# A change to a kernel

A Trainium2 kernel in raw Bass. Each change is traced through the code before it is run; then its result is given, and at the end why.

## The inputs

From the reference program:

~~~python
D_MODEL = 1024
BATCH = 1
SEQ = 256
DEPTH = 2
HEAD_DIM = 64
ATTN_SCALE = HEAD_DIM ** -0.5
SWA_HEADS = D_MODEL // 128
SWA_KV_HEADS = SWA_HEADS // 4
SWA_GROUP = SWA_HEADS // SWA_KV_HEADS
SWA_WINDOW = 128
SWA_BLOCK = 128
SC_WIDTH = D_MODEL // 2
SC_KSIZE = 3
MOBA_HEADS = D_MODEL // 128
MOBA_BLOCK = 256
MOBA_TOPK = 3
MOBA_QCHUNK = 32
N_ALIBI_HEADS = SWA_HEADS + MOBA_HEADS
FFN_HIDDEN = -(-8 * D_MODEL // (3 * 256)) * 256
ALPHA = (2 * DEPTH) ** 0.25
BETA = (8 * DEPTH) ** -0.25
LN_EPS = 1e-5
A_Q = SWA_HEADS * HEAD_DIM
A_KV = SWA_KV_HEADS * HEAD_DIM
C_QKV = MOBA_HEADS * HEAD_DIM
PROJ_SIZES = (A_Q, A_KV, A_KV,
              SC_WIDTH, SC_WIDTH, SC_WIDTH,
              C_QKV, C_QKV, C_QKV,
              D_MODEL, D_MODEL, D_MODEL)
PROJ_SPLITS = tuple(int(s) for s in np.cumsum(PROJ_SIZES)[:-1])
PROJ_WIDTH = int(sum(PROJ_SIZES))
CTX_LEN = 256
GRID_W = 64
EPS = 1e-6
HALF = 0.5
D_FF = 2816
N_ADA = 9
CONV_CH = 384
CONV_K = 31
N_HEADS = 8
def setup_inputs(seed=0):
    out = dict(first_inputs(seed))
    for name, value in second_inputs(seed + 1).items():
        if name != "x":
            out[name + "_2"] = value
    return out
def setup_inputs(seed=0):
    import zlib
    import numpy as np
    out = dict(_drawn_inputs(seed))
    spreads = {}
    factors = {'attn_sinks': 8.0,
     'ctx_2': 4.66,
     'g_ffn1_2': 8.0,
     'g_mix_2': 8.0,
     'b_dw_2': 32.433,
     'ln_g_conv_2': 46.503,
     'ln_b_conv_2': 51.507,
     'b_pw_conv_2': 32.049,
     'g_qnorm_2': 8.0,
     'w_uq_2': 2.749,
     'g_kvnorm_2': 8.0,
     'b_fourier_2': 31.445,
     'b_bgate_2': 24.105,
     'g_ffn2_2': 8.0,
     'g_final_2': 7.764}
    for name, (base, spread) in spreads.items():
        noise = np.random.default_rng([zlib.crc32(name.encode()), seed]).standard_normal(out[name].shape)
        drawn = base * np.exp(spread * noise) if base else spread * noise
        out[name] = jnp.asarray(drawn.astype(out[name].dtype))
    for name, factor in factors.items():
        out[name] = (out[name] * factor).astype(out[name].dtype)
    return out
~~~

## The kernel

This version passes the check below. Parts that the changes do not touch are left out, as marked.

~~~python
from contextlib import ExitStack
import numpy as np
import concourse.bass as bass
from concourse import mybir
ALU = mybir.AluOpType
ACT = mybir.ActivationFunctionType
F32 = mybir.dt.float32
F32R = mybir.dt.float32r
AX_X = mybir.AxisListType.X
P = 128
L = 2
D = 1024
DT = D // P
S = 256
QT = S // P
HD = 64
H = 8
FF = 2816
# ... lines 19 to 26 stand in the diff
SLOTS = 4
AHEAD = 3
SLOT = 8 * P
NADA = 9
CT = 3
# ... lines 32 to 34 left out
QK = HD + ROPE
QLT, KVT = 3, 2
# ... lines 37 to 63 left out
class Plan:
    def __init__(self):
        self.start, self.count, self.kt, self.offset = {}, {}, [], []
        at = 0
# ... lines 68 to 74 left out
        self.ada, at, loads = {}, 0, [0] * 4
# ... lines 76 to 86 left out
    def freed(self, u):
        return u // SLOTS
class Tally:
    def __init__(self, eng, sem):
        self.eng, self.sem, self.n, self.per, self.it = eng, sem, 0, 0, 0
    def add(self, ins, k=1):
        ins.then_inc(self.sem, k)
        self.n += k
        return ins
    def wait(self, k=0):
        self.n += k
        self.eng.wait_ge(self.sem, self.n + self.per * self.it)
    def enter(self, it, per):
        self.it, self.per, self.at = it, per, self.n
# ... lines 101 to 111 left out
        for t, per in tallies:
            t.enter(i, per)
        body(i)
        for t, _ in tallies:
            t.leave(iters)
def columns(parts):
    out, at = {}, 0
    for name, n in parts:
        out[name] = (at, n)
        at += n
    return out, at
PAR1, NPAR1 = columns([("ln1_g", L * DT), ("ln1_b", L * DT), ("ln2_g", L * DT), ("ln2_b", L * DT),
                       ("conv_w", L * 3 * 4), ("sinks", L * H * QT)])
PAR2, NPAR2 = columns([("g_ffn1", L * DT), ("g_mix", L * DT), ("g_ffn2", L * DT), ("w_dw", L * TAPS * CT),
                       ("b_dw", L * CT), ("ln_g", L * CT), ("ln_b", L * CT), ("b_pw", L * DT),
# ... lines 127 to 133 stand in the diff
    plan = Plan()
    U = plan.start
    T2 = 2 * S
    with ExitStack() as ctx:
        def sem(name):
            return ctx.enter_context(nc.semaphore(name))
        def sb(where, name, shape, dt=F32):
            return where.enter_context(nc.sbuf_tensor(name, shape, dt))
# ... lines 142 to 152 left out
        small = sb(ctx, "small", [P, 5, H * QT])
        smallc = sb(ctx, "smallc", [P, 3, H * QT])
        ident, ones = cst0[:, 0:P], cst0[:, P:2 * P]
        ln_eps, rms_eps = cst0[:, 2 * P:2 * P + 1], cst0[:, 2 * P + 1:2 * P + 2]
        one = ExitStack()
        gates = sb(one, "gates", [P, 24, S])
        qa = sb(one, "qa", [P, 4, S])
        ka = sb(one, "ka", [P, S])
        va = sb(one, "va", [P, QT, P])
        qc = sb(one, "qc", [P, 4, S])
        kc = sb(one, "kc", [P, 4, S])
        vc = sb(one, "vc", [P, QT, 4 * P])
        bbb = sb(one, "bbb", [P, 12, S])
        x1 = sb(one, "x1", [P, DT, S])
        x1hi = sb(one, "x1hi", [P, DT, S], F32R)
        x1lo = sb(one, "x1lo", [P, DT, S], F32R)
        y1hi = sb(one, "y1hi", [P, 12, S], F32R)
        y1lo = sb(one, "y1lo", [P, 12, S], F32R)
        lg = sb(one, "lg", [P, 2 * H, S])
# ... lines 172 to 182 stand in the diff
        yhi = sb(two, "yhi", [P, 9, T2], F32R)
        ylo = sb(two, "ylo", [P, 9, T2], F32R)
        big1 = sb(two, "big1", [P, DT, T2])
        big2 = sb(two, "big2", [P, DT, T2])
# ... lines 187 to 208 left out
        banks = [ctx.enter_context(nc.psum_tensor(f"bank{b}", [P, 512], F32)) for b in range(SLOTS)]
        aux = ctx.enter_context(nc.psum_tensor("aux", [P, 4, 512], F32))
        banks += [aux[:, b, :] for b in range(4)]
        def p1(name, l, n):
            at, _ = PAR1[name]
            return par1[:, at + l * n:at + (l + 1) * n]
        def p2(name, l, n):
            at, _ = PAR2[name]
# ... lines 217 to 223 stand in the diff
        s_low = sem("unit_low_ready")
        s_used = sem("unit_used")
        s_free = [sem(f"bank_read{s}") for s in range(SLOTS)]
        s_ada_land = [sem(f"ada_landed{s}") for s in range(4)]
# ... lines 228 to 230 left out
        s_const = sem("constants_landed")
# ... lines 232 to 238 left out
        s_sread = sem("scores_read")
        s_prob = sem("probs_ready")
        s_outv = sem("out_ready")
        s_aval = sem("act_value_ready")
        s_mid = sem("first_block_out")
        s_ahi = sem("act_high_ready")
        s_sq = sem("squares_ready")
        s_nsq = sem("norm_squares_ready")
        s_aop = sem("act_operand_ready")
        s_pt = sem("turned_probs_ready")
        s_stat = sem("sum_ready")
        s_mean = sem("token_value_ready")
# ... lines 251 to 256 stand in the diff
        s_csq = sem("conv_squares_ready")
        s_cdev = sem("conv_deviation_ready")
        s_cmean = sem("conv_mean_ready")
        s_cvar = sem("conv_variance_ready")
# ... lines 261 to 268 left out
        def after(u):
            return s_free[u % SLOTS], plan.freed(u) + 1
# ... lines 271 to 274 left out
        def _(sp):
            def load(u, it=0, per=0):
# ... lines 277 to 283 left out
                sp.dma_start(raw[:, u % SLOTS, 0:n], src.rearrange("(p n) -> p n", p=P)).then_inc(s_land[u % SLOTS], 16)
            def run(u0, n, per):
                iters = n // per
                if iters > 1:
                    with sp.Fori(0, iters - 1) as i:
                        for j in range(per):
                            load(u0 + j, i, per)
                for u in range(u0 + max(iters - 1, 0) * per, u0 + n):
                    load(u)
            load(0)
            load(1)
            sp.dma_start(x1[:, :, :], xT.rearrange("p (t s) -> p t s", t=DT)).then_inc(s_x, 16)
            for u in range(2, SLOTS):
                load(u)
# ... lines 298 to 311 stand in the diff
            for m in range(DT):
                sp.wait_ge(s_outv, m + 1)
                sp.dma_start(out[:, m * S:(m + 1) * S], big1[:, m, S:T2]).then_inc(s_out, 16)
            sp.wait_ge(s_out, 16 * DT)
        @block.gpsimd
        def _(pool):
            free = {"up00": ("merge0", 23), "up10": ("merge1", 23), "fup100": ("down12", 7),
                    "fup200": ("bout0", 0), "fup110": ("fdown202", 7)}
            pool.wait_ge(s_used, SLOTS)
            pool.dma_start(cs[:, :, :], c_d.rearrange("p (s d) -> p s d", s=2)).then_inc(s_c, 16)
            for name, (first, per, _, _) in plan.ada.items():
                if name in free:
                    stage, j = free[name]
                    pool.wait_ge(*after(U[stage] + j))
                if name == "fup100":
                    pool.wait_ge(s_mid, DT)
                def load(r, i):
                    n = P * D
                    at = (first + r) * n
                    src = w_ada[at:at + n] if i is None else w_ada[bass.ds(per * n * i + at, n)]
                    to = ring(name)[r]
# ... lines 333 to 343 left out
        def _(act):
            val, stat, turned, head = (Tally(act, s) for s in (s_val, s_stat, s_turned, s_head))
            sc = nc.scalar
            def high(u, it=0, per=0):
                if u >= plan.units:
                    return
                act.wait_ge(s_land[u % SLOTS], 16 * (u // SLOTS + 1) + 16 * (per // SLOTS) * it)
                if u >= SLOTS:
                    act.wait_ge(s_used, u - SLOTS + 1 + per * it)
                n = plan.kt[u] * P
                sc.copy(whi[:, u % SLOTS, 0:n], raw[:, u % SLOTS, 0:n]).then_inc(s_high, 1)
            def stream(u0, n, per, evac, tallies=()):
                iters = n // per
                def body(i):
                    for j in range(per):
                        evac(j, i)
                        high(u0 + j + AHEAD, i, per)
                repeat(act, iters - 1, body, tallies)
                for j in range(per):
                    evac(j, iters - 1)
                    high(u0 + n - per + j + AHEAD)
            def done(u0, j, i, per):
# ... lines 366 to 371 stand in the diff
            high(1)
            act.wait_ge(s_x, 16)
            for m in range(DT):
# ... lines 375 to 399 stand in the diff
                def evac(j, i):
                    k = j // 2
                    if j % 2 == 0:
                        done(u0, j, i, 4)
                        sc.activation(sg(k)[:, c0:c1], bank(u0, j)[:, c0:c1], ACT.Silu).then_inc(read(u0, j), 1)
                    else:
                        act.wait_ge(*after_at(u0, j, i, 4))
                        sc.copy(ht[:, 2 * i + k, c0:c1], hid(k)[:, c0:c1]).then_inc(s_ahi, 1)
                stream(u0, plan.count[f"{stage}{c}"], 4, evac)
            def norm1(g, b, last):
                sc.preload_act_table(ACT.Sqrt)
                for m in range(0, DT, 2):
                    val.wait(1)
                    sc.activation(lg[:, m:m + 2, :], x1[:, m:m + 2, :], ACT.Square).then_inc(s_nsq, 1)
                stat.wait(1)
                sc.activation(tok[:, 1, 0:QT], aux[:, 0:QT, 0], ACT.Sqrt, bias=ln_eps, scale=1.0 / D).then_inc(s_aval, 1)
                for m in range(DT):
# ... lines 417 to 419 left out
                    if last:
                        sc.activation(h[:, m, S:T2], lg[:, m, :], ACT.Identity, bias=bm, scale=gm).then_inc(s_mid, 1)
                    else:
                        sc.activation(x1hi[:, m, :], lg[:, m, :], ACT.Identity, bias=bm, scale=gm)
                        sc.activation(x1[:, m, :], lg[:, m, :], ACT.Identity, bias=bm, scale=gm).then_inc(s_ahi, 1)
            for l in range(L):
# ... lines 426 to 428 left out
                for j in range(18):
                    high(u0 + j + AHEAD)
                    done(u0, j, 0, 0)
                    if j == 5:
                        sc.copy(va[:, :, :], bank(u0, j)[:, 0:S].rearrange("p (t c) -> p t c", t=QT)
                                ).then_inc(read(u0, j), 1)
                    elif j >= 14:
                        t, first = j % 2, j - j % 2
                        sc.copy(vc[:, t, (first - 14) * P:(first - 12) * P],
                                bank(u0, first)[:, t * S:(t + 1) * S]).then_inc(read(u0, first + 1 - t), 1)
# ... lines 439 to 470 stand in the diff
                for c, n in enumerate(CHUNKS):
                    hidden(f"up{l}", c, 0, S, lambda k: lg[:, k, :], lambda k: lg[:, 2 + k, :], y1hi)
                    stream(U[f"down{l}{c}"], 8, 4, lambda j, i: None)
                norm1(p1("ln2_g", l, DT), p1("ln2_b", l, DT), l == L - 1)
            act.wait_ge(s_mid, DT)
            def square(m, c0, u0):
                if u0:
                    act.wait_ge(*after(u0 + m))
# ... lines 479 to 484 left out
            def norm2(l, which, c0, ready):
# ... lines 486 to 489 left out
                sc.activation(tok[:, 1, c0 // P:4], aux[:, c0 // P:4, 0], ACT.Sqrt, bias=rms_eps,
                              scale=1.0 / D).then_inc(s_aval, 1)
                if which is None:
                    return
                for m in range(DT):
                    val.wait(1)
                    for s in range(c0 // S, 2):
                        cols = slice(s * S, (s + 1) * S)
                        ins = sc.activation(uhi[:, m, cols], big1[:, m, cols], ACT.Identity,
                                            bias=mods(l, 3 * which)[:, m, s:s + 1])
# ... lines 500 to 507 left out
            def attention2(l, s):
# ... lines 509 to 511 left out
                def exp(n):
                    val.wait(1)
                    sc.activation(pp[:, n % 2, 0:nk], score_bank[n % 3][:, 0:nk], ACT.Exp, bias=small[:, 1, n:n + 1],
                                  scale=QK ** -0.5, accum_out=small[:, 2, n:n + 1]).then_inc(s_aval, 1)
# ... lines 516 to 638 left out
        def _(dve):
# ... lines 640 to 642 left out
            def low(u, it=0, per=0):
                if u >= plan.units:
                    return
                dve.wait_ge(s_high, u + 1 + per * it)
                n = plan.kt[u] * P
                ve.tensor_tensor(wlo[:, u % SLOTS, 0:n], raw[:, u % SLOTS, 0:n],
                                 whi[:, u % SLOTS, 0:n].bitcast(F32), ALU.subtract).then_inc(s_low, 1)
            def stream(u0, n, per, evac, tallies=()):
                iters = n // per
                def body(i):
                    for j in range(per):
                        evac(j, i)
                        low(u0 + j + AHEAD, i, per)
                repeat(dve, iters - 1, body, tallies)
                for j in range(per):
                    evac(j, iters - 1)
                    low(u0 + n - per + j + AHEAD)
            def done(u0, j, i, per):
                dve.wait_ge(s_used, u0 + j + per * i + 1)
            def bank(u0, j):
                return banks[(u0 + j) % SLOTS]
            def read(u0, j):
                return s_free[(u0 + j) % SLOTS]
            def rest(dst, src, hi):
                ve.tensor_tensor(dst, src, hi.bitcast(F32), ALU.subtract).then_inc(s_split, 1)
            def chained(ins):
                step.add(ins)
                step.wait()
            nothing = lambda j, i: None
# ... lines 672 to 678 left out
            def ada(name, j, i):
                first, per, loads, before = plan.ada[name]
                for o in range(2 * per):
# ... lines 682 to 686 left out
                    if o == 0 and not (isinstance(i, int) and before + i == 0):
                        dve.wait_ge(s_ada_mod, i + before)
                    if not (isinstance(i, int) and first + o + i == 0):
                        dve.wait_ge(s_ada_sum, 2 * per * i + (2 * first + o))
                    out_ = waste2 if name[0] == "f" else waste1
                    ve.tensor_tensor_reduce(out_, ring(name)[r],
                                            cs[:, s, :].rearrange("p (a b) -> p a b", a=out_.shape[1]), 1.0, 0.0,
                                            ALU.mult, ALU.add, sums[:, o:o + 1]).then_inc(s_ada_sum, 1)
                if j == 3:
                    dve.wait_ge(s_ada_sum, 2 * per * i + 2 * (first + per))
                    ve.tensor_tensor(
                        mod[:, :, :, :].rearrange("p l t s -> p (l t) s")[:, bass.ds(per * i + first, per), :],
# ... lines 699 to 741 stand in the diff
                    step.add(ve.tensor_tensor(bbb[:, 0:4, :], bbb[:, 0:4, :], bbb[:, 8:12, :], ALU.mult))
                elif part < 4:
                    w = p1("conv_w", l, 12)
                    step.wait()
                    k, d = 3 - part, part - 1
                    for j in range(4):
                        wk = w[:, 4 * k + j:4 * k + j + 1]
                        if d == 0:
                            ins = ve.tensor_scalar(bbb[:, 8 + j, :], bbb[:, j, :], wk, None, ALU.mult)
                        else:
                            ins = ve.scalar_tensor_tensor(bbb[:, 8 + j, d:S], bbb[:, j, 0:S - d], wk,
                                                          bbb[:, 8 + j, d:S], ALU.mult, ALU.add)
                        step.add(ins)
                elif part == 4:
                    step.wait()
                    ve.tensor_tensor(bbb[:, 8:12, :], bbb[:, 8:12, :], bbb[:, 4:8, :], ALU.mult).then_inc(s_val, 1)
                else:
                    ahi.wait(1)
                    rest(y1lo[:, 4:8, :], bbb[:, 8:12, :], y1hi[:, 4:8, :])
# ... lines 761 to 800 left out
            def residual1(u0, first, last=True):
                def evac(j, i):
                    done(u0, j, i, 4)
                    m = 4 * i + j
                    if first:
                        ins = ve.scalar_tensor_tensor(x1[:, m, :], x1[:, m, :], ALPHA, bank(u0, j)[:, 0:S],
                                                      ALU.mult, ALU.add)
                    else:
                        ins = ve.tensor_tensor(x1[:, m, :], x1[:, m, :], bank(u0, j)[:, 0:S], ALU.add)
                    ins.then_inc(read(u0, j), 1)
                    if last and m:
                        dve.wait_ge(*after(u0 + m))
                        if m > 1:
                            step.wait()
                        ins = ve.tensor_tensor(xsum, x1[:, 0, :] if m == 1 else xsum, x1[:, m, :], ALU.add)
                        if m < DT - 1:
                            step.add(ins)
                        else:
                            ins.then_inc(s_dop, 1)
                stream(u0, 8, 4, evac)
# ... lines 821 to 851 stand in the diff
                    if br == 2:
                        dve.wait_ge(*after_at(u0, j, i, 12))
                        mg = lg[:, 3 + (j // 3) % 2, :]
                        chained(ve.tensor_tensor(lg[:, 0, :], lg[:, 0, :], lg[:, 1, :], ALU.add))
                        ve.tensor_tensor(mg, lg[:, 0, :], lg[:, 2, :], ALU.add).then_inc(s_val, 1)
                        ahi.wait(1)
# ... lines 858 to 866 left out
            def norm2(l, which, c0):
# ... lines 868 to 887 left out
                for m in range(DT + 2):
                    if m < DT:
                        for s, cols in halves:
                            ins = ve.scalar_tensor_tensor(big1[:, m, cols], h[:, m, cols], scl[:, which, m, s:s + 1],
# ... lines 892 to 1105 left out
        def _(pe):
            te = nc.tensor
            split, sq, dop, aop, prob, pt = (Tally(pe, s) for s in (s_split, s_sq, s_dop, s_aop, s_prob, s_pt))
            def two_units(u, hi, lo, c0, c1, late=8):
# ... lines 1110 to 1114 left out
                def products(v, k):
                    w, s, out_ = slice(k * P, (k + 1) * P), v % SLOTS, banks[v % SLOTS][:, c0:c1]
# ... lines 1117 to 1122 left out
                for k in range(n - late):
                    split.wait(1)
# ... lines 1125 to 1128 left out
                for k in range(max(n - late, 0), n):
                    split.wait(1)
                    products(u, k)
                    products(u + 1, k)
            def by_token(src, t0, t1):
                dop.wait(1)
                for t in range(t0, t1):
                    ins = te.matmul(banks[4 + t][:, 0:1], src[:, t * P:(t + 1) * P], ones[:, 0:1],
                                    start=True, stop=True)
                ins.then_inc(s_stat, 1)
# ... lines 1139 to 1150 stand in the diff
                    te.matmul(out_, whi[:, u % SLOTS, w], lo(k)[:, c0:c1], start=False, stop=False)
                    ins = te.matmul(out_, wlo[:, u % SLOTS, w], hi(k)[:, c0:c1], start=False,
                                    stop=k == plan.kt[u] - 1)
                ins.then_inc(s_used, 1)
            def units_v(u, n, hi, lo, tt):
                for v in range(u, u + n):
                    pe.wait_ge(s_low, v + 1)
                    pe.wait_ge(s_free[v % SLOTS], plan.freed(v))
                s = slice(u % SLOTS, u % SLOTS + n)
                assert s.stop <= SLOTS
                for t in range(tt):
                    at = t * n * P
                    out_ = banks[(u + at // 512) % SLOTS][:, at % 512:at % 512 + n * P]
# ... lines 1164 to 1171 left out
            def stream(u0, n, per, hi, lo, c0, c1, ready=False, late=8):
                iters = n // per
                first = 0
                if ready:
                    two_units(u0, lambda k: hi(0, k), lambda k: lo(0, k), c0, c1, late)
                    for j in range(2, per):
                        unit(u0, j, 0, 0, lambda k: hi(j, k), lambda k: lo(j, k), c0, c1)
                    first = 1
                def body(i):
                    for j in range(per):
                        unit(u0 + first * per, j, i, per, lambda k: hi(j, k), lambda k: lo(j, k), c0, c1)
# ... lines 1183 to 1224 stand in the diff
                spread(banks[7][:, 0:S], rs1)
            for l in range(L):
                u0 = U[f"qkv{l}"]
                hi_, lo_ = (lambda k: x1hi[:, k, :]), (lambda k: x1lo[:, k, :])
                two_units(u0, hi_, lo_, 0, S)
                for j in range(2, 18):
                    if j == 5:
                        units_v(u0 + j, 1, hi_, lo_, QT)
                    elif j >= 14:
                        if j % 2 == 0:
# ... lines 1235 to 1253 stand in the diff
                norm1()
                for c, n in enumerate(CHUNKS):
                    stream(U[f"up{l}{c}"], 2 * n, 4, x1h, x1l, 0, S, ready=c == 0)
                    stream(U[f"down{l}{c}"], 8, 4, tile(y1hi), tile(y1lo), 0, S, ready=True, late=1)
# ... lines 1258 to 1268 left out
            def attention2(l, s):
# ... lines 1270 to 1272 left out
                def scores(n):
                    hh, qt = n // QT, n % QT
# ... lines 1275 to 1279 left out
                def turn_(n):
                    prob.wait(1)
                    for k in range(nk // P):
                        ins = te.transpose(banks[6 + n % 2][:, k * P:(k + 1) * P], pp[:, n % 2, k * P:(k + 1) * P], ident)
                    ins.then_inc(s_turned, 1)
                def outputs(n):
                    pt.wait(1)
                    hh, qt = n // QT, n % QT
                    if n % 4 == 0 and n >= 8:
                        split.wait(1)
                    r = slice(HD * (hh % 2), HD * (hh % 2) + HD)
                    for k in range(nk // P):
                        ins = te.matmul(banks[hh // 2 % 2][r, qt * P:(qt + 1) * P], vt[:, k, hh * HD:(hh + 1) * HD],
                                        pp[:, 2 + n % 2, k * P:(k + 1) * P], start=k == 0, stop=k == nk // P - 1)
                    if n % 4 == 3:
                        ins.then_inc(s_head, 1)
# ... lines 1296 to 1387 left out
def tiles(w, cols=P):
# ... lines 1389 to 1393 left out
def weight_stream(a):
    out = []
    for l in range(L):
# ... lines 1397 to 1399 left out
        br = [tiles(a[f"w_branch_{x}"][l]) for x in "abc"]
# ... lines 1401 to 1403 left out
    for l in range(L):
        for f in "12":
            if f == "2":
# ... lines 1407 to 1415 left out
                br = [tiles(a[x][l]) for x in ("w_pw_conv_2", "w_o_mla_2", "w_fourier_2")]
# ... lines 1417 to 1427 left out
def constants():
    c0 = np.zeros((P, NCST0), np.float32)
    c0[:, 0:P] = np.eye(P)
    c0[:, P:2 * P] = 1.0
    c0[:, 2 * P], c0[:, 2 * P + 1] = LN_EPS, EPS
# ... lines 1433 to 1441 stand in the diff
    ar, ac = (t // 64)[:, None] * inv, (t % 64)[:, None] * inv
    ang = np.concatenate([ar, ar, ac, ac], 1).T
    sign = np.where(np.arange(ROPE) % ax < ax // 2, -1.0, 1.0)[:, None]
    c2 = np.zeros((P, NCST2), np.float32)
# ... lines 1446 to 1452 left out
def layouts(a):
# ... lines 1454 to 1456 left out
    sinks = np.broadcast_to(a["attn_sinks"].reshape(1, L, H, 1), (P, L, H, QT)).reshape(P, -1)
# ... lines 1458 to 1462 left out
    c0, c1, c2, dft = constants()
# ... lines 1464 to 1480 left out
~~~

## The check

Each version is built for the chip and then run in the instruction-level simulator with its race detector on. The run must end, and the outputs must be finite and agree with the reference within bounds. A version can fail by a data race, a semaphore race, a deadlock, NaN or inf, wrong values, a read of memory that it has not written, or a refusal by the build. The simulator fills memory that was never written with NaN and refuses most reads of bytes that still belong to an earlier tile. The race detector takes semaphore waits and drains, with what follows from them, as order. Queue order serves between TensorE's matmuls and transposes, except in the row-tile case below; on another engine it does not order a compute instruction's write after an earlier compute instruction's read, whatever the distance. It also counts as data races, when nothing orders them, two engines on one PSUM bank and 32-partition quadrant, reads included; two matmuls from different row tiles of one tiling mode into one bank and quadrant; and two Pool instructions in which different Q7 cores both read or both write the same 16 partitions, the cores being counted from each operand's start partition. A wait on an engine's compute instruction covers its earlier compute instructions. Most reads of SBUF or PSUM bytes last written under another tensor's name are refused, padding included.

## Change 1, to the kernel above

~~~diff
--- before.py
+++ after.py
@@ -19,8 +19,12 @@
 FT = FF // P
 CHUNKS = [8, 8, FT - 16]
 ALPHA = (2 * L) ** 0.25
-CONV_AT = 2
-SCORES_AT = [8, 10, 12, 14, 16, 18, 20, 22]
+BESIDE_UNITS = 36
+GROUP = 4
+GROUP_AT = [0, 7, 14, 21]
+CONV_AT = {12: 0, 13: 1, 19: 2, 20: 3, 26: 4, 28: 5}
+CONV_HIGH_AT = 27
+TRI = 3 * P
 LN_AT = [6, 8]
 LN_EPS = 1e-5
 EPS = 1e-6
@@ -127,7 +131,7 @@
                        ("g_qnorm", L * QLT), ("g_kvnorm", L * KVT), ("b_four", L * DT),
                        ("b_bgate", L * 3 * DT), ("g_final", DT), ("b_ada", L * NADA * DT)])
 CST0, NCST0 = columns([("ident", P), ("ones", P), ("eps", 2)])
-CST1, NCST1 = columns([("dist_a", QT * S), ("dist_c", QT * S)])
+CST1, NCST1 = columns([("dist_a", TRI), ("dist_c", TRI)])
 CST2, NCST2 = columns([("cos", S), ("sin", S)])
 DFT, NDFT = columns([("chan", 2 * P), ("tok", QT * 2 * S)])
 def program(nc, xT, ctxT, w_stream, w_ada, c_d, par1_d, par2_d, cst0_d, cst1_d, cst2_d, dft_d, out):
@@ -172,11 +176,9 @@
         pt1 = sb(one, "pt1", [P, 2, QT * S])
         par1 = sb(one, "par1", [P, NPAR1])
         cst1 = sb(one, "cst1", [P, NCST1])
+        peak = sb(one, "peak", [P, 2 * H, 3])
         one.close()
-        with ExitStack() as place:
-            sb(place, "lgc_ahead", [P, 24 * S + 4 * S + S + QT * P + 2 * 4 * S + QT * 4 * P + 12 * S + DT * S])
-            lgc = sb(place, "lgc", [P, 2 * H, S])
-        logits = {"a": lg, "c": lgc}
+        logits = lg[:, :, :].rearrange("p a b -> p (a b)")
         two = ExitStack()
         uhi = sb(two, "uhi", [P, DT, T2], F32R)
         ulo = sb(two, "ulo", [P, DT, T2], F32R)
@@ -217,7 +219,14 @@
             return par2[:, at + l * n:at + (l + 1) * n]
         def mods(l, n):
             return mod[:, l, n * DT:(n + 1) * DT, :]
-        dist = {k: cst1[:, CST1[f"dist_{k}"][0]:CST1[f"dist_{k}"][0] + QT * S] for k in "ac"}
+        dist = {k: cst1[:, CST1[f"dist_{k}"][0]:CST1[f"dist_{k}"][0] + TRI] for k in "ac"}
+        def kind_of(g):
+            return "ac"[g // 2], small if g < 2 else smallc
+        def logit_cols(g, k):
+            at = (GROUP * (g % 2) + k) * 2 * S
+            return slice(at, at + TRI)
+        def in_group(i, first, n=GROUP):
+            return [(g, i - at - first) for g, at in enumerate(GROUP_AT) if 0 <= i - at - first < n]
         cos, sin = cst2[HD:QK, 0:S], cst2[HD:QK, S:2 * S]
         s_land = [sem(f"unit_landed{s}") for s in range(SLOTS)]
         s_high = sem("unit_high_ready")
@@ -251,6 +260,7 @@
         s_score = sem("scores_ready")
         s_turned = sem("probs_turned")
         s_head = sem("heads_ready")
+        s_gate = sem("gates_ready")
         s_conv = sem("convolved")
         s_centred = sem("conv_centred")
         s_scaled = sem("conv_scaled")
@@ -298,14 +308,16 @@
             for name, n in plan.count.items():
                 per = 12 if name.startswith("bm") else SLOTS
                 first = SLOTS if U[name] == 0 else 0
-                run(U[name] + first, n - first, per)
                 if name == "qkv0":
+                    run(U[name] + first, 6, per)
+                    first += 6
                     sp.dma_start(par1[:, :], par1_d).then_inc(s_const, 16)
                     sp.dma_start(cst0[:, :], cst0_d).then_inc(s_const, 16)
                     sp.dma_start(cst1[:, :], cst1_d).then_inc(s_const, 16)
                     sp.dma_start(cst2[:, :], cst2_d).then_inc(s_const, 16)
                     sp.dma_start(par2[:, :], par2_d).then_inc(s_const, 16)
                     sp.dma_start(h[:, :, 0:S], ctxT.rearrange("p (t s) -> p t s", t=DT)).then_inc(s_const, 16)
+                run(U[name] + first, n - first, per)
                 if name.startswith("mix"):
                     sp.wait_ge(s_used, U[name] + 1)
                     sp.dma_start(dft[:, 0:NDFT], dft_d).then_inc(s_dft, 16)
@@ -366,6 +378,8 @@
                 act.wait_ge(s_used, u0 + j + per * i + 1)
             def bank(u0, j):
                 return banks[(u0 + j) % SLOTS]
+            def pair(u0, j):
+                return banks[(u0 + j) % 2]
             def read(u0, j):
                 return s_free[(u0 + j) % SLOTS]
             high(0)
@@ -375,25 +389,35 @@
                 sc.copy(x1hi[:, m, :], x1[:, m, :]).then_inc(s_ahi, 1)
             for u in range(2, AHEAD):
                 high(u)
-            def exp1(kind, h0):
-                sm = small if kind == "a" else smallc
-                lo = logits[kind]
-                val.wait(1)
-                for n in range(QT * h0, QT * (h0 + 4)):
-                    sc.activation(lo[:, n, :], lo[:, n, :], ACT.Exp, bias=sm[:, 1, n:n + 1],
-                                  scale=HD ** -0.5, accum_out=sm[:, 2, n:n + 1]).then_inc(s_aval, 1)
-                if kind == "a" and h0:
-                    sc.activation(small[:, 3, :], small[:, 4, :], ACT.Exp).then_inc(s_aval, 1)
-            def outputs1(y0):
-                for n in range(H + 1):
-                    if n < H:
-                        turned.wait(1)
-                        b = banks[6 + n % 2]
-                        sc.copy(pt1[:, n % 2, 0:S], b[:, 0:S])
-                        sc.copy(pt1[:, n % 2, S + P:2 * S], b[:, S + P:2 * S]).then_inc(s_pt, 1)
-                    if n >= 1 and n % 2 == 0:
-                        head.wait(1)
-                        sc.copy(y1hi[:, y0 + n // 2 - 1, :], banks[n // 2 - 1][:, 0:S]).then_inc(s_ahi, 1)
+            def exp1(g, k):
+                kind, sm = kind_of(g)
+                if k == 0:
+                    val.wait(1)
+                at, n = logit_cols(g, k).start, QT * (GROUP * (g % 2) + k)
+                for qt, cols in enumerate((slice(at, at + P), slice(at + P, at + TRI))):
+                    sc.activation(logits[:, cols], logits[:, cols], ACT.Exp, bias=sm[:, 1, n + qt:n + qt + 1],
+                                  scale=HD ** -0.5, accum_out=sm[:, 2, n + qt:n + qt + 1]).then_inc(s_aval, 1)
+                if kind == "a" and k == GROUP - 1:
+                    r = slice(n + QT - QT * GROUP, n + QT)
+                    sc.activation(small[:, 3, r], small[:, 4, r], ACT.Exp).then_inc(s_aval, 1)
+            def turned1(k):
+                turned.wait(1)
+                sc.copy(pt1[:, k % 2, 0:TRI], banks[6 + k % 2][:, 0:TRI]).then_inc(s_pt, 1)
+            def high1(g, half):
+                head.wait(1)
+                j = 2 * (g % 2) + half
+                sc.copy(y1hi[:, (0, 8)[g // 2] + j, :], banks[2 + half][:, 0:S]).then_inc(s_ahi, 1)
+            def attend1(i):
+                for g, k in in_group(i, 10):
+                    turned1(k)
+                for first, half in ((13, 0), (15, 1)):
+                    for g, _ in in_group(i, first, 1):
+                        high1(g, half)
+                if i == CONV_HIGH_AT:
+                    val.wait(1)
+                    sc.copy(y1hi[:, 4:8, :], bbb[:, 8:12, :]).then_inc(s_ahi, 1)
+                for g, k in in_group(i, 5):
+                    exp1(g, k)
             def hidden(stage, c, c0, c1, sg, hid, ht):
                 u0 = U[f"{stage}{c}"]
                 sc.preload_act_table(ACT.Silu)
@@ -439,32 +463,30 @@
                     else:
                         sc.copy(dst[j], bank(u0, j)[:, 0:S]).then_inc(read(u0, j), 1)
                 u1 = U[f"bbb{l}"]
-                def evac_b(j, i):
-                    done(u1, j, i, 4)
-                    sc.copy(bbb[:, 4 * i + j, :], bank(u1, j)[:, 0:S]).then_inc(read(u1, j), 1)
-                stream(u1, 12, 4, evac_b)
-                u2 = U[f"gate{l}"]
                 if l == 0:
                     act.wait_ge(s_const, 6 * 16)
                     act.wait_ge(s_c, 16)
                     sc.activation(cs[:, :, :], cs[:, :, :], ACT.Silu).then_inc(s_aval, 1)
-                for j in range(24):
-                    high(u2 + j + AHEAD)
-                    done(u2, j, 0, 0)
-                    sc.activation(gates[:, j, :], bank(u2, j)[:, 0:S], ACT.Sigmoid).then_inc(read(u2, j), 1)
-                    if j == CONV_AT + 10:
-                        val.wait(1)
-                        sc.copy(y1hi[:, 4:8, :], bbb[:, 8:12, :]).then_inc(s_ahi, 1)
                 sc.preload_act_table(ACT.Exp)
-                for kind in "ac":
-                    exp1(kind, 0)
-                    exp1(kind, 4)
-                outputs1(0)
-                outputs1(8)
+                for i in range(BESIDE_UNITS):
+                    high(u1 + i + AHEAD)
+                    done(u1, i, 0, 0)
+                    to = bbb[:, i, :] if i < 12 else gates[:, i - 12, :]
+                    sc.copy(to, pair(u1, i)[:, 0:S]).then_inc(read(u1, i), 1)
+                    attend1(i)
+                attend1(BESIDE_UNITS)
+                sc.preload_act_table(ACT.Sigmoid)
+                def gate_rows(i):
+                    for br in range(3):
+                        t = slice(br * DT + 4 * i, br * DT + 4 * i + 4)
+                        sc.activation(gates[:, t, :], gates[:, t, :], ACT.Sigmoid).then_inc(s_gate, 1)
+                gate_rows(0)
                 def evac_m(j, i):
                     if j % 3 == 2:
                         val.wait(1)
                         sc.copy(x1hi[:, 4 * i + j // 3, :], lg[:, 3 + (j // 3) % 2, :]).then_inc(s_ahi, 1)
+                    if j == 5 and isinstance(i, int) and i == 0:
+                        gate_rows(1)
                 stream(U[f"merge{l}"], 24, 12, evac_m, [(val, 4)])
                 stream(U[f"out{l}"], 8, 4, lambda j, i: None)
                 norm1(p1("ln1_g", l, DT), p1("ln1_b", l, DT), False)
@@ -699,43 +721,65 @@
                         sums[:, 0:2 * per].rearrange("p (t s) -> p t s", s=2),
                         par2[:, bass.ds(per * i + (first + PAR2["b_ada"][0]), per)].unsqueeze(2)
                         .to_broadcast([P, per, 2]), ALU.add).then_inc(s_ada_mod, 1)
-            def logits1(kind, hh):
-                sm, lo = (small if kind == "a" else smallc), logits[kind]
+            def logits1(l, g, k):
+                kind, sm = kind_of(g)
+                hh = GROUP * (g % 2) + k
                 score.wait(1)
+                if g >= 2:
+                    dve.wait_ge(s_turned, 2 * H * l + GROUP * (g - 2) + k + 1)
                 slope = SLOPES[hh if kind == "a" else H + hh]
-                chained(ve.scalar_tensor_tensor(
-                    lo[:, 2 * hh:2 * hh + 2, :], dist[kind].rearrange("p (t s) -> p t s", t=2), -slope * HD ** 0.5,
-                    banks[4 + hh % 2][:, :].rearrange("p (t s) -> p t s", t=2), ALU.mult, ALU.add))
-                ve.tensor_reduce(sm[:, 0, 2 * hh:2 * hh + 2], lo[:, 2 * hh:2 * hh + 2, :], AX_X,
+                cols = logit_cols(g, k)
+                chained(ve.scalar_tensor_tensor(logits[:, cols], dist[kind], -slope * HD ** 0.5,
+                                                banks[4 + hh % 2][:, 0:TRI], ALU.mult, ALU.add))
+                ve.tensor_reduce(peak[:, GROUP * g + k, :], logits[:, cols].rearrange("p (b c) -> p b c", b=3), AX_X,
                                  ALU.max).then_inc(s_sread, 1)
-            def biases1(kind, l, h0):
-                sread[0] += 4
-                dve.wait_ge(s_sread, sread[0])
-                r = slice(QT * h0, QT * (h0 + 4))
+            def biases1(l, g):
+                kind, sm = kind_of(g)
+                dve.wait_ge(s_sread, 2 * H * l + GROUP * (g + 1))
+                r = slice(QT * GROUP * (g % 2), QT * GROUP * (g % 2 + 1))
+                top = sm[:, 0, r].rearrange("p (h q) -> p h q", q=QT)
+                pk = peak[:, GROUP * g:GROUP * (g + 1), :]
                 if kind == "a":
                     sinks = p1("sinks", l, H * QT)[:, r]
-                    chained(ve.tensor_scalar(small[:, 3, r], sinks, HD ** 0.5, None, ALU.mult))
+                    step.add(ve.tensor_scalar(small[:, 3, r], sinks, HD ** 0.5, None, ALU.mult))
+                step.add(ve.tensor_scalar(top[:, :, 0], pk[:, :, 0], 1.0, None, ALU.mult))
+                chained(ve.tensor_tensor(top[:, :, 1], pk[:, :, 1], pk[:, :, 2], ALU.max))
+                if kind == "a":
                     chained(ve.tensor_tensor(small[:, 0, r], small[:, 0, r], small[:, 3, r], ALU.max))
                     chained(ve.tensor_scalar(small[:, 1, r], small[:, 0, r], -HD ** -0.5, None, ALU.mult))
                     ve.tensor_tensor(small[:, 4, r], sinks, small[:, 1, r], ALU.add).then_inc(s_val, 1)
                 else:
                     ve.tensor_scalar(smallc[:, 1, r], smallc[:, 0, r], -HD ** -0.5, None, ALU.mult).then_inc(s_val, 1)
-            def scale1(kind):
-                sm, lo = (small if kind == "a" else smallc), logits[kind]
-                aval.wait(H * QT)
-                if kind == "a":
-                    aval.wait(1)
-                    chained(ve.tensor_tensor(small[:, 2, :], small[:, 2, :], small[:, 3, :], ALU.add))
-                chained(ve.reciprocal(sm[:, 2, :], sm[:, 2, :]))
-                for hh in range(H):
-                    for n in (2 * hh, 2 * hh + 1):
-                        ins = ve.tensor_scalar(lo[:, n, :], lo[:, n, :], sm[:, 2, n:n + 1], None, ALU.mult)
-                    ins.then_inc(s_prob, 1)
-            def outputs1(y0):
-                for j in range(H // 2):
-                    ahi.wait(1)
-                    rest(y1lo[:, y0 + j, :], banks[j][:, 0:S], y1hi[:, y0 + j, :])
-            sread = [0]
+            def scale1(g, k):
+                kind, sm = kind_of(g)
+                if k == 0:
+                    r = slice(QT * GROUP * (g % 2), QT * GROUP * (g % 2 + 1))
+                    aval.wait(QT * GROUP)
+                    if kind == "a":
+                        aval.wait(1)
+                        chained(ve.tensor_tensor(small[:, 2, r], small[:, 2, r], small[:, 3, r], ALU.add))
+                    chained(ve.reciprocal(sm[:, 2, r], sm[:, 2, r]))
+                at, n = logit_cols(g, k).start, QT * (GROUP * (g % 2) + k)
+                for qt, cols in enumerate((slice(at, at + P), slice(at + P, at + TRI))):
+                    ins = ve.tensor_scalar(logits[:, cols], logits[:, cols], sm[:, 2, n + qt:n + qt + 1], None, ALU.mult)
+                ins.then_inc(s_prob, 1)
+            def low1(g, half):
+                ahi.wait(1)
+                j = 2 * (g % 2) + half
+                t = (0, 8)[g // 2] + j
+                rest(y1lo[:, t, :], banks[2 + half][:, 0:S], y1hi[:, t, :])
+            def attend1(l, i):
+                for g, k in in_group(i, 9):
+                    scale1(g, k)
+                for g, k in in_group(i, 0):
+                    logits1(l, g, k)
+                for g, _ in in_group(i, 4, 1):
+                    biases1(l, g)
+                for first, half in ((13, 0), (15, 1)):
+                    for g, _ in in_group(i, first, 1):
+                        low1(g, half)
+                if i in CONV_AT:
+                    short_conv(l, CONV_AT[i])
             def short_conv(l, part):
                 if part == 0:
                     dve.wait_ge(*after(U[f"bbb{l}"] + 11))
@@ -821,31 +865,18 @@
             for l in range(L):
                 for u in range(U[f"qkv{l}"], U[f"qkv{l}"] + 18):
                     low(u + AHEAD)
-                stream(U[f"bbb{l}"], 12, 4, nothing)
                 if l == 0:
                     dve.wait_ge(s_const, 6 * 16)
                     aval.wait(1)
-                for j in range(24):
-                    low(U[f"gate{l}"] + j + AHEAD)
-                    if j in range(CONV_AT, CONV_AT + 10, 2):
-                        short_conv(l, (j - CONV_AT) // 2)
-                    if j == CONV_AT + 11:
-                        short_conv(l, 5)
-                    if j in SCORES_AT:
-                        logits1("a", SCORES_AT.index(j))
-                biases1("a", l, 0)
-                biases1("a", l, 4)
-                for h0 in (0, 4):
-                    for hh in range(h0, h0 + 4):
-                        logits1("c", hh)
-                    biases1("c", l, h0)
-                scale1("a")
-                scale1("c")
-                outputs1(0)
-                outputs1(8)
+                for i in range(BESIDE_UNITS):
+                    low(U[f"bbb{l}"] + i + AHEAD)
+                    attend1(l, i)
+                attend1(l, BESIDE_UNITS)
                 u0 = U[f"merge{l}"]
                 def evac_m(j, i):
                     br, m = j % 3, 4 * i + j // 3
+                    if j < 3:
+                        dve.wait_ge(s_gate, 6 * l + 3 * i + j + 1)
                     done(u0, j, i, 12)
                     ve.tensor_tensor(lg[:, br, :], gates[:, br * DT + m, :], bank(u0, j)[:, 0:S],
                                      ALU.mult).then_inc(read(u0, j), 1)
@@ -1139,12 +1170,14 @@
             def spread(bank_, diagonal):
                 dop.wait(1)
                 te.matmul(bank_, ones, diagonal, start=True, stop=True).then_inc(s_mean, 1)
-            def unit(u0, j, i, per, hi, lo, c0, c1):
+            def unit(u0, j, i, per, hi, lo, c0, c1, paired=False):
                 u = u0 + j
                 pe.wait_ge(s_low, u + 1 + per * i)
-                if plan.freed(u):
+                if paired:
+                    pe.wait_ge(*after(u - 2))
+                elif plan.freed(u):
                     pe.wait_ge(s_free[u % SLOTS], plan.freed(u) + per // SLOTS * i)
-                out_ = banks[u % SLOTS][:, c0:c1]
+                out_ = banks[u % (2 if paired else SLOTS)][:, c0:c1]
                 for k in range(plan.kt[u]):
                     w = slice(k * P, (k + 1) * P)
                     te.matmul(out_, whi[:, u % SLOTS, w], hi(k)[:, c0:c1], start=k == 0, stop=False)
@@ -1183,42 +1216,44 @@
                 repeat(pe, iters - first, body, [])
             tile = lambda t: (lambda j, k: t[:, k, :])
             x1h, x1l = tile(x1hi), tile(x1lo)
-            def scores1(kind, heads, before):
-                for hh in heads:
-                    if before + hh >= 2:
-                        pe.wait_ge(s_sread, before + hh - 1)
-                    g, j = (hh // 4, hh % 4) if kind == "a" else (hh % 2, hh // 2)
-                    q, k = (qa, ka[:, :]) if kind == "a" else (qc, kc[:, hh // 2, :])
-                    r = slice(HD * g, HD * g + HD)
-                    for qt in range(QT):
-                        ins = te.matmul(banks[4 + hh % 2][:, qt * S:(qt + 1) * S], q[r, j, qt * P:(qt + 1) * P],
-                                        k[r, :], start=True, stop=True)
-                    ins.then_inc(s_score, 1)
-            def outputs1(kind, v):
-                lo = logits[kind]
-                def turn_(hh):
-                    prob.wait(1)
-                    b = banks[6 + hh % 2]
-                    te.transpose(b[:, 0:P], lo[:, 2 * hh, 0:P], ident)
-                    te.transpose(b[:, P:S], lo[:, 2 * hh + 1, 0:P], ident)
-                    te.transpose(b[:, S + P:2 * S], lo[:, 2 * hh + 1, P:S], ident).then_inc(s_turned, 1)
-                def outputs(hh):
-                    pt.wait(1)
-                    if kind == "c" and hh % 2 == 0:
-                        split.wait(1)
-                    c = hh // 4 if kind == "a" else hh
-                    r = slice(HD * (hh % 2), HD * (hh % 2) + HD)
-                    b = banks[hh // 2]
-                    te.matmul(b[r, 0:S], v[:, 0, c * HD:(c + 1) * HD], pt1[:, hh % 2, 0:S], start=True, stop=False)
-                    ins = te.matmul(b[r, P:S], v[:, 1, c * HD:(c + 1) * HD], pt1[:, hh % 2, S + P:2 * S],
-                                    start=False, stop=True)
-                    if hh % 2:
-                        ins.then_inc(s_head, 1)
-                for hh in range(H + 1):
-                    if hh < H:
-                        turn_(hh)
-                    if hh:
-                        outputs(hh - 1)
+            def scores1(l, g, k):
+                kind, _ = kind_of(g)
+                hh, n = GROUP * (g % 2) + k, 2 * H * l + GROUP * g + k
+                if n >= 2:
+                    pe.wait_ge(s_sread, n - 1)
+                half, j = (hh // 4, hh % 4) if kind == "a" else (hh % 2, hh // 2)
+                q, keys = (qa, ka[:, :]) if kind == "a" else (qc, kc[:, hh // 2, :])
+                r = slice(HD * half, HD * half + HD)
+                b = banks[4 + hh % 2]
+                te.matmul(b[:, 0:P], q[r, j, 0:P], keys[r, 0:P], start=True, stop=True)
+                te.matmul(b[:, P:TRI], q[r, j, P:S], keys[r, :], start=True, stop=True).then_inc(s_score, 1)
+            def turn1(g, k):
+                prob.wait(1)
+                b, at = banks[6 + k % 2], logit_cols(g, k).start
+                for t in range(3):
+                    ins = te.transpose(b[:, t * P:(t + 1) * P], logits[:, at + t * P:at + (t + 1) * P], ident)
+                ins.then_inc(s_turned, 1)
+            def outputs1(g, k):
+                kind, _ = kind_of(g)
+                hh = GROUP * (g % 2) + k
+                pt.wait(1)
+                if g and k % 2 == 0:
+                    split.wait(2 if (g, k) == (3, 2) else 1)
+                c, v = (hh // 4, va) if kind == "a" else (hh, vc)
+                r = slice(HD * (hh % 2), HD * (hh % 2) + HD)
+                b = banks[2 + k // 2]
+                te.matmul(b[r, 0:S], v[:, 0, c * HD:(c + 1) * HD], pt1[:, k % 2, 0:S], start=True, stop=False)
+                ins = te.matmul(b[r, P:S], v[:, 1, c * HD:(c + 1) * HD], pt1[:, k % 2, S:TRI],
+                                start=False, stop=True)
+                if hh % 2:
+                    ins.then_inc(s_head, 1)
+            def attend1(l, i):
+                for g, k in in_group(i, 0):
+                    scores1(l, g, k)
+                for g, k in in_group(i, 10):
+                    turn1(g, k)
+                for g, k in in_group(i, 11):
+                    outputs1(g, k)
             def norm1():
                 spread(banks[6][:, 0:S], xsum)
                 by_token(lg[:, 0, :], 0, QT)
@@ -1235,19 +1270,17 @@
                             units_v(u0 + j, 2, hi_, lo_, QT)
                     else:
                         unit(u0, j, 0, 0, hi_, lo_, 0, S)
-                stream(U[f"bbb{l}"], 12, 4, x1h, x1l, 0, S)
-                for j in range(24):
-                    unit(U[f"gate{l}"], j, 0, 0, hi_, lo_, 0, S)
-                    if j + 1 in SCORES_AT:
+                for i in range(BESIDE_UNITS):
+                    unit(U[f"bbb{l}"], i, 0, 0, hi_, lo_, 0, S, True)
+                    if i == 0:
+                        pe.wait_ge(*after(U[f"qkv{l}"] + 13))
+                        pe.wait_ge(s_const, 6 * 16)
+                    if i == 8:
                         pe.wait_ge(*after(U[f"qkv{l}"] + 17))
-                        scores1("a", [SCORES_AT.index(j + 1)], 2 * H * l)
-                pe.wait_ge(*after(U[f"gate{l}"] + 23))
-                pe.wait_ge(s_const, 6 * 16)
-                scores1("c", range(H), 2 * H * l + H)
-                split.wait(1)
-                outputs1("a", va)
-                outputs1("c", vc)
-                split.wait(4)
+                    attend1(l, i)
+                split.wait(2)
+                for i in (-2, -1):
+                    pe.wait_ge(*after(U[f"merge{l}"] + i))
                 stream(U[f"merge{l}"], 24, 12, lambda j, k: y1hi[:, 4 * (j % 3) + k, :],
                        lambda j, k: y1lo[:, 4 * (j % 3) + k, :], 0, S)
                 stream(U[f"out{l}"], 8, 4, x1h, x1l, 0, S, ready=True, late=1)
@@ -1433,9 +1466,9 @@
     q = (np.arange(QT)[None, :, None] * P + np.arange(P)[:, None, None])
     d = (q - np.arange(S)[None, None, :]).astype(np.float64)
     far = 1e30
-    da = np.where((d >= 0) & (d < 128), d, far).reshape(P, -1)
-    dc = np.where(d >= 0, d, far).reshape(P, -1)
-    c1 = np.concatenate([da, dc], 1).astype(np.float32)
+    da = np.where((d >= 0) & (d < 128), d, far)
+    dc = np.where(d >= 0, d, far)
+    c1 = np.concatenate([x for y in (da, dc) for x in (y[:, 0, 0:P], y[:, 1, :])], 1).astype(np.float32)
     ax = ROPE // 2
     t = np.arange(S)
     inv = 1.0 / (10000.0 ** (np.arange(ax // 2) * 2.0 / ax))
~~~

### Trace

1. Hunks in order.
 - Constants: `GROUP_AT = [0, 7, 14, 21]`, `CONV_AT` as a dict, `TRI = 384`. `dist_a`/`dist_c` shrink from 512 to 384 columns.
 - SBUF: `peak` [P,16,3] is new, `lgc` is gone, and `logits` is a flat view of `lg`. `s_gate` is new.
 - SP: the constants are loaded after qkv unit 9.
 - ACT: raw gate copies from `pair` banks, `exp1`, `turned1`, `high1`, and late `gate_rows`.
 - DVE: `logits1`, `biases1`, `scale1`, `low1` and conv parts by unit number; merge waits on `s_gate`.
 - PE: `paired` units in banks 0/1, scores in 4/5, transposes in 6/7, outputs in 2/3.
 - Host: `c1` is repacked.

2. SP. `run(4, 6, 4)` has iters 1, so it loads 4..9 plainly. Then `run(10, 8, 4)` has iters 2: the loop loads 10..13 and the tail 14..17. No unit is missed. ACT, DVE and PE wait for `6 * 16` only after their qkv work or after unit 18, so the loads do not depend on those waits.

3. Layout. `c1` is [a q0 keys 0:128, a q1 keys 0:256, then c likewise], 768 columns, equal to `NCST1`. Scores write `b[:, 0:P]` and `b[:, P:TRI]` in the same order. Transposes give key block 0 for q0 and q1 in 0:256 and key block 1 for q1 in 256:384. `outputs1` uses 0:S with v block 0, then S:TRI onto columns P:S. Values agree. The second `start=True` in the score bank clears bits only, and the first product is already complete, so its data stay.

4. Bank handover at unit 18 (layer 0). `pe.wait_ge(*after(u - 2))` is unit 16. The last pair's t=1 read increments slot `first`, so `after(16)` covers both halves of bank 0, and the `vc` writes too. Unit 19 goes to bank 1 and waits for 17. In layer 1, taking 154 units per layer from the printed counts, unit 172 goes to bank 0 and waits for 170, ACT's last qkv read. In the middle, unit 30 waits for copy 28, the last reader of bank 0. ACT reads `banks[(u0 + j) % 2]`, the same bank. Closed.

5. Scores. n = 16l+4g+k waits for `s_sread` n-1, so head n-2 in the same bank has been read. That also separates row tiles: kind a heads 3 (rows 0:64) and 5 (rows 64:128) share bank 5 with the read between. The q and k writes are covered by `after(U[qkv]+13)`.

6. Do groups 2 and 3 overwrite live logits? Their columns equal those of g-2. DVE waits `s_turned >= 16l + 4(g-2) + k + 1`. Turns run in (g,k) order, one increment per head, so for (2,0) the value is 1, meaning head (0,0) is transposed. Iterations are 14 against 10, so there is no stall cycle. Slot maximum is 7*512+384 = 3968 of 4096.

7. `s_val`: DVE produces biases at i = 4, 11, 18, 25 and conv part 4 at 26. ACT waits at 5, 12, 19, 26 (exp) and 27 (conv high). The orders match. `s_ahi` around the conv: ACT makes (2,0) at 27, then conv at 27, (2,1) at 29. DVE takes 27, 28, 29. Match.

8. `s_aval`: ACT makes 9, 9, 8, 8. DVE waits 8+1, 8+1, 8, 8. The sink exp covers `r` = 0:8 and 8:16, the slice that `biases1` wrote. Each `small[:, 2, r]` is summed only after those waits.

9. `s_split`: increments at i = 13, 15, 20, 22, 27, 28 (conv), 29, 34, 36, nine in all. PE waits reach 1 (1,0), 2 (1,2), 3 (2,0), 4 (2,2), 5 (3,0), 7 (3,2), then 9. For (3,2) into bank 3 the needed one is (2,1), the seventh. `split.wait(2 if (g, k) == (3, 2) else 1)` closes it. `low1` itself waited on ACT's copy, so the two readers of a bank do not overlap.

10. Banks 6/7 and `pt1`. `turn1(g,k)` overwrites the bank of k-2. PE's `outputs1(g,k-2)` waited on `s_pt` one iteration earlier. ACT overwrites `pt1[:, k%2]` after `turned.wait(1)`, and that transpose follows `outputs1(k-2)` on PE. Between groups there are three iterations. Outputs in banks 2/3 start at i=11, after the qkv reads. Paired heads use different quadrants (rows 0:64 and 64:128), so a start by one leaves the other's bits.

11. DVE hazards. The two `step.add` calls and `chained` in `biases1` end in a wait before `top` is read. `peak` is written by the reduce that increments `s_sread`, and read after `4(g+1)`. Conv parts each begin with `step.wait()`, and interleaved chained operations only raise the count. Part 0 waits for unit bbb+11 at i=12.

12. Gate rows: does ACT read its own writes unordered? `gate_rows(0)` reads rows 0-3, 8-11, 16-19, the last copied at i=31. `done` for unit 35 implies PE had waited for copy 33. Covered. `gate_rows(1)` reads up to row 23 (i=35), for which no ACT wait in the loop suffices. It runs at merge j=5 after `val.wait(1)`. That value follows merge units, and PE waited `after(U[merge] + i)` for i = -2, -1 before them. Copies 34 and 35 are ordered.

13. Does `isinstance(i, int) and i == 0` ever hold, given that the body of `repeat` is partly left out? In `residual1`, also 2 iterations, the body tests `m == 1` and `m < DT - 1` and calls `after(u0 + m)`, which needs Python integers. So the single repeated pass gets the integer 0. `gate_rows(1)` runs once, making six `s_gate` increments. DVE waits 1, 2, 3 for i=0 and 4, 5, 6 for i=1, plus 6l. ACT reaches j=5 from DVE's m=1, which needs only the first three. No cycle.

14. Merge start. Banks 2/3 are free by split 9, banks 0/1 by copies 34 and 35. DVE overwrites `lg[:, 0..4]` after `done` of merge units, which follow every transpose on PE.

15. Cross-engine progress. At i, DVE scale needs ACT ≤ i-1, PE turn needs DVE i-1, PE outputs need ACT i-1, ACT exp needs DVE i-1, and `low1` needs ACT i, which needs PE i. PE unit i needs `low` made at DVE i-3. Every edge goes back or forward within one consistent order, and the tail calls at 36 cover `high1` and `low1` of (3,1).

16. Space: `lg` now serves both kinds and `cst1` falls by 256 words against 48 for `peak`. The second block's DVE and PE code is partly left out, so a use there of the removed `sread` cannot be seen.

17. Weighing: no fault was met. The riskiest access is ACT's sigmoid over gate rows 22-23, closed by PE's waits on units 34 and 35 before merge, together with ACT's `val.wait(1)`. The forecast is a pass.

Verdict before the run: it passes the check (chance of passing: 85 in 100).

### Result

The version passed the check. It also gave the right result on a Trainium2 chip.

## Why change 1 passed

A near version failed with a data race:

~~~text
PsumBankConflict: PSUM bank conflict (core 0): Activation READ(bank0) and the earlier PE WRITE(bank0) both use PSUM bank 0, partitions 0-31, and nothing orders them: the earlier instruction is PE instruction #841 and engine Activation is only synchronized with PE instructions through #824.
Prior Instruction I-14554 :  PE Matmult out=[dt.float32@bank0_set:[[512, 128], [1, 256]]] in=[dt.float32r@x1hi_set+1024:[[2048, 128], [1, 256]], dt.float32r@wlo_set+512:[[4096, 128], [1, 128]]] start_tensor_calc=False stop_tensor_calc=False tile_size=(128, 128) tile_position=(0, 0) 
[cut]
~~~

From that version to this one:

~~~diff
--- before.py
+++ after.py
@@ -379,4 +379,6 @@
             def bank(u0, j):
                 return banks[(u0 + j) % SLOTS]
+            def pair(u0, j):
+                return banks[(u0 + j) % 2]
             def read(u0, j):
                 return s_free[(u0 + j) % SLOTS]
@@ -405,5 +407,5 @@
                 head.wait(1)
                 j = 2 * (g % 2) + half
-                sc.copy(y1hi[:, (0, 8)[g // 2] + j, :], banks[j][:, S:2 * S]).then_inc(s_ahi, 1)
+                sc.copy(y1hi[:, (0, 8)[g // 2] + j, :], banks[2 + half][:, 0:S]).then_inc(s_ahi, 1)
             def attend1(i):
                 for g, k in in_group(i, 10):
@@ -471,5 +473,5 @@
                     done(u1, i, 0, 0)
                     to = bbb[:, i, :] if i < 12 else gates[:, i - 12, :]
-                    sc.copy(to, bank(u1, i)[:, 0:S]).then_inc(read(u1, i), 1)
+                    sc.copy(to, pair(u1, i)[:, 0:S]).then_inc(read(u1, i), 1)
                     attend1(i)
                 attend1(BESIDE_UNITS)
@@ -766,5 +768,5 @@
                 j = 2 * (g % 2) + half
                 t = (0, 8)[g // 2] + j
-                rest(y1lo[:, t, :], banks[j][:, S:2 * S], y1hi[:, t, :])
+                rest(y1lo[:, t, :], banks[2 + half][:, 0:S], y1hi[:, t, :])
             def attend1(l, i):
                 for g, k in in_group(i, 9):
@@ -1169,10 +1171,12 @@
                 dop.wait(1)
                 te.matmul(bank_, ones, diagonal, start=True, stop=True).then_inc(s_mean, 1)
-            def unit(u0, j, i, per, hi, lo, c0, c1):
+            def unit(u0, j, i, per, hi, lo, c0, c1, paired=False):
                 u = u0 + j
                 pe.wait_ge(s_low, u + 1 + per * i)
-                if plan.freed(u):
+                if paired:
+                    pe.wait_ge(*after(u - 2))
+                elif plan.freed(u):
                     pe.wait_ge(s_free[u % SLOTS], plan.freed(u) + per // SLOTS * i)
-                out_ = banks[u % SLOTS][:, c0:c1]
+                out_ = banks[u % (2 if paired else SLOTS)][:, c0:c1]
                 for k in range(plan.kt[u]):
                     w = slice(k * P, (k + 1) * P)
@@ -1234,11 +1238,11 @@
                 hh = GROUP * (g % 2) + k
                 pt.wait(1)
-                if kind == "c" and hh % 2 == 0:
-                    split.wait(1)
+                if g and k % 2 == 0:
+                    split.wait(2 if (g, k) == (3, 2) else 1)
                 c, v = (hh // 4, va) if kind == "a" else (hh, vc)
                 r = slice(HD * (hh % 2), HD * (hh % 2) + HD)
-                b = banks[hh // 2]
-                te.matmul(b[r, S:2 * S], v[:, 0, c * HD:(c + 1) * HD], pt1[:, k % 2, 0:S], start=True, stop=False)
-                ins = te.matmul(b[r, S + P:2 * S], v[:, 1, c * HD:(c + 1) * HD], pt1[:, k % 2, S:TRI],
+                b = banks[2 + k // 2]
+                te.matmul(b[r, 0:S], v[:, 0, c * HD:(c + 1) * HD], pt1[:, k % 2, 0:S], start=True, stop=False)
+                ins = te.matmul(b[r, P:S], v[:, 1, c * HD:(c + 1) * HD], pt1[:, k % 2, S:TRI],
                                 start=False, stop=True)
                 if hh % 2:
@@ -1268,5 +1272,5 @@
                         unit(u0, j, 0, 0, hi_, lo_, 0, S)
                 for i in range(BESIDE_UNITS):
-                    unit(U[f"bbb{l}"], i, 0, 0, hi_, lo_, 0, S)
+                    unit(U[f"bbb{l}"], i, 0, 0, hi_, lo_, 0, S, True)
                     if i == 0:
                         pe.wait_ge(*after(U[f"qkv{l}"] + 13))
@@ -1275,5 +1279,7 @@
                         pe.wait_ge(*after(U[f"qkv{l}"] + 17))
                     attend1(l, i)
-                split.wait(5)
+                split.wait(2)
+                for i in (-2, -1):
+                    pe.wait_ge(*after(U[f"merge{l}"] + i))
                 stream(U[f"merge{l}"], 24, 12, lambda j, k: y1hi[:, 4 * (j % 3) + k, :],
                        lambda j, k: y1lo[:, 4 * (j % 3) + k, :], 0, S)
~~~

The easiest place to break was PSUM sharing, because attention now runs beside the 36 projection units. In the near version the units rotated over `banks[u % SLOTS]`, columns 0:S, while head outputs were read from `banks[j][:, S:2 * S]`. Disjoint columns do not help: the check's rule, also on the Trainium skill's PSUM page, goes by bank and 32-partition quadrant.

The message names a PE unit product (`x1hi`, `wlo`) writing bank 0 and an Activation read of bank 0, synchronized only through PE #824 while the write is #841. The reader is likely the near `high1` copy: `head.wait(1)` covers the outputs, not units issued later.

Here units write `banks[u % (2 if paired else SLOTS)]` and ACT reads them through `pair`. Outputs use `banks[2 + k // 2]`, and `high1` and `low1` read `banks[2 + half]`. Reuse is ordered by `pe.wait_ge(*after(u - 2))` for units, and for outputs by `split.wait(2 if (g, k) == (3, 2) else 1)`, where the extra count is the convolution's. `split.wait(2)` and the waits on `U[f"merge{l}"] + i` cover the return to four banks. In the kernel before the change, outputs began only after `pe.wait_ge(*after(U[f"gate{l}"] + 23))`, with no unit running beside them.

The trace in hindsight. The forecast was right. Steps 4, 9 and 10 decided it: units in banks 0/1, outputs in 2/3, and nine `s_split` increments matched by nine waited. Step 17 ranked the gate rows as riskiest; the near run broke on the bank split instead.

Step 11 is false: "Conv parts each begin with `step.wait()`". Only parts 1 to 4 do; part 0 begins with `dve.wait_ge(*after(U[f"bbb{l}"] + 11))` and part 5 with `ahi.wait(1)`. The conclusion stands.

Step 13 inferred from `residual1` how the partly left-out `repeat` runs one pass, and step 16 left a use of `sread` open. The pass settles both for build and simulator: `gate_rows(1)` ran and nothing used the removed name.

To carry over. When work with its own PSUM outputs is moved beside a rotating stream of matmul units, check that the two use different banks or quadrants, since disjoint columns do not separate engines, and recount the waits where banks change hands.
